# A change to a kernel

A Trainium2 kernel in raw Bass. Each change is traced through the code before it is run; then its result is given, and at the end why.

## The inputs

From the reference program:

~~~python
D_MODEL = 1024
BATCH = 1
SEQ = 512
DEPTH = 1
HEAD_DIM = 64
N_HEADS_NSA = 8
N_KV_NSA = 2
GROUP_NSA = N_HEADS_NSA // N_KV_NSA
N_HEADS_FOX = 8
MIX_WIDTH = (N_HEADS_NSA + N_HEADS_FOX) * HEAD_DIM
NSA_Q_W = N_HEADS_NSA * HEAD_DIM
NSA_KV_W = N_KV_NSA * HEAD_DIM
FOX_W = N_HEADS_FOX * HEAD_DIM
PROJ_SIZES = (NSA_Q_W, NSA_KV_W, NSA_KV_W, NSA_KV_W, NSA_KV_W, NSA_KV_W, NSA_KV_W,
              3 * N_HEADS_NSA, FOX_W, FOX_W, FOX_W, N_HEADS_FOX)
IN_WIDTH = sum(PROJ_SIZES)
D_FF = 2816
D_PLE = 256
ROPE_THETA = 500000.0
ROT_DIM = HEAD_DIM // 4
CMP_BLOCK = 32
CMP_STRIDE = 16
CMP_HIDDEN = 256
SEL_BLOCK = 64
SEL_TOPK = 16
WINDOW = 512
NSA_Q_BLOCK = 32
FOX_Q_BLOCK = 128
FORCED_SCORE = 1e6
EPS = 1e-6
NEG = -1e30
N_META = 16
HGRN_HEADS = 8
HGRN_EXPAND = 128
HGRN_FDIM = HGRN_HEADS * HGRN_EXPAND
HGRN_VDIM = D_MODEL
HGRN_HEAD_V = HGRN_VDIM // HGRN_HEADS
CONV_DIM = D_MODEL
CONV_WIDTH = 3
FFN_CONV_WIDTH = 3
CHUNK = 64
IN_TOTAL = sum(IN_SIZES)
def setup_inputs(seed=0):
    out = dict(first_inputs(seed))
    for name, value in second_inputs(seed + 1).items():
        if name != "x":
            out[name + "_2"] = value
    return out
def setup_inputs(seed=0):
    import zlib
    import numpy as np
    out = dict(_drawn_inputs(seed))
    spreads = {}
    factors = {'q_norm_nsa': 2.757,
     'k_norm_cmp': 3.819,
     'k_norm_slc': 5.796,
     'k_norm_win': 6.628,
     'cmp_pos_k': 8.0,
     'cmp_pos_v': 3.469,
     'ffn2_norm': 3.491,
     'ple_gate_norm': 6.872,
     'ple_norm': 2.844,
     'lb_param_2': 8.0,
     'attn_norm_w_2': 4.246,
     'hgrn_norm_w_2': 61.747,
     'ffn_norm_w_2': 26.692,
     'ffn_conv_b_2': 40.075,
     'final_norm_w_2': 7.79}
    for name, (base, spread) in spreads.items():
        noise = np.random.default_rng([zlib.crc32(name.encode()), seed]).standard_normal(out[name].shape)
        drawn = base * np.exp(spread * noise) if base else spread * noise
        out[name] = jnp.asarray(drawn.astype(out[name].dtype))
    for name, factor in factors.items():
        out[name] = (out[name] * factor).astype(out[name].dtype)
    return out
~~~

## The kernel

This version passes the check below. Parts that the changes do not touch are left out, as marked.

~~~python
from contextlib import ExitStack
import concourse.bass as bass
from concourse import mybir
F32 = mybir.dt.float32
F32R = mybir.dt.float32r
BF16 = mybir.dt.bfloat16
U8 = mybir.dt.uint8
ACT = mybir.ActivationFunctionType
ALU = mybir.AluOpType
AX_X = mybir.AxisListType.X
P = 128
D = 1024
KD = D // P
S = 512
M = 16
T = M + S
TT = S // P
F = 2816
FT = F // P
HD = 64
NH = 8
NKV = 2
DP = 256
CB, CS = 32, 16
NC = (S - CB) // CS + 1
CH = 256
HB = T // 2
UNIT = 2048
UC = UNIT // KD
EPS = 1e-6
NEG = -1e30
VH = 8
HG = VH // 2
LEVELS = 9
QA, KC, GA_C, QF, FL_C = 0, 512, 1280, 1304, 2840
U_QA, U_KC, U_VC, U_KS, U_VS, U_KW, U_VW, U_QF, U_KF, U_VF = 0, 4, 5, 6, 7, 8, 9, 10, 14, 18
U_N = 22
NORMED = [0, 1, 2, 3, 6, 8] + list(range(10, 18))
USQ = [range(0, 6), range(6, 10), range(10, 14)]
ROPED = [4, 0, 1, 2, 3, 6, 8]
# ... lines 41 to 46 left out
W_PLP = W_DN2 + 11
W_PLG = W_PLP + 1
# ... lines 49 to 52 left out
W_END = W_DN3 + 11
GATE_UNIT = W_IN1 + 5
FL0 = 32
C_Q, C_F, C_V, C_G, C_B, C_C, C_X, C_GA, C_GB = [D * n for n in range(9)]
ROWS = [
# ... lines 58 to 63 left out
HEAD_ROWS = ["q_norm_nsa", "k_norm_slc", "k_norm_win", "q_norm_fox", "k_norm_fox", "k_norm_cmp"]
NROWS = [sum(n for _, n in r) for r in ROWS]
NROWS[2] += len(HEAD_ROWS)
def column(name, c=0):
    for t, rows in enumerate(ROWS):
        at = 0
        for n, k in rows:
            if n == name:
                return t, at + c
            at += k
        if t == 2:
            return t, at + HEAD_ROWS.index(name)
    raise KeyError(name)
def raw_count(u):
    return 16 * (u // 2 + 1) + (32 if u >= GATE_UNIT and u % 2 == GATE_UNIT % 2 else 0)
def used_count(u):
    return 1 + 2 * (u + 1) + 6 * sum(u >= w for w in (W_DN1 + 10, W_DN2 + 10, W_PLP, W_DN3 + 10))
NSA_STEPS = [(hh, i, b) for hh in range(4) for i in range(TT) for b in (0, 1, 2)]
FOX_STEPS = [(hh, i, 0) for hh in range(4) for i in range(TT)]
NSA_KEYS = [(b, t, g) for g in range(NKV) for b, t in enumerate((U_KS, U_KW))]
LAG_T, LAG_V, LAG_O = 2, 4, 5
STEPS = 2 * len(NSA_STEPS) + 2 * len(FOX_STEPS)
GATE_OF = (2, 0, 1)
def slot(s):
    return s % 12
def tile0(first):
    return used_count(first - 1) if first else 1
def level_sequence():
    seq, b = [], 0
    for lv in range(-1, LEVELS):
        for n in range(VH):
            seq.append((lv, n, b % 7))
            b += 1
        if 1 << max(lv, 0) < M:
            seq.append((lv, META, 7))
    return seq
def level_updates():
    n, out = 1, {}
    for lv in range(-1, LEVELS):
        for g in range(2):
            n += 2 if 0 <= lv < LEVELS - 1 else 1
            out[lv, g] = n
        if lv < 0:
            n += 1
        elif 1 << lv < M:
            n += 3 if 2 << lv < M else 1
        out[lv, META] = n
    return out
HID_BANK = [2, 3, 6, 7]
META = -1
E_BANK = [7, 0, 1, 2, 3, 4, 7, 0]
LEVEL_SEQ = level_sequence()
LEVEL_UP = level_updates()
LEVEL_CP0 = sum(lv < 7 for lv, _, _ in LEVEL_SEQ)
P2 = 5
N_ROWS = sum(len(r) for r in ROWS) + 2 * len(HEAD_ROWS)
N_CONST = 7
SLAB = 212800
def build(nc, a, out):
    ctx = ExitStack()
    with ctx:
        place = {"end": 0}
        def area(nbytes):
            at = place["end"]
            place["end"] = at + (nbytes + 31) // 32 * 32
            return at
        base = (nc.sbuf_base + 31) // 32 * 32
        ctx.enter_context(nc.sbuf_tensor("slab", [P, SLAB // 4], F32))
        def at(name, shape, off, dt=F32):
            return nc.alloc_sbuf_tensor_at(name, shape, dt, offset=base + off)
        def sb(name, shape, dt=F32):
            n = 1 if dt == U8 else 2 if dt == BF16 else 4
            for x in shape[1:]:
                n *= x
            return at(name, shape, area(n), dt)
        h = sb("h", [P, KD, T])
        XN = area(2 * KD * T * 4)
# ... lines 141 to 145 left out
        TMP = area(4 * T * 4)
        tmp = at("tmp", [P, 4, T], TMP)
# ... lines 148 to 152 left out
        COS = area(2 * S * 4)
# ... lines 154 to 159 left out
        ones1 = sb("ones1", [P, 1])
        epsc = sb("epsc", [P, 1])
        negones = sb("negones", [FL0 + NH, P])
        headsel = sb("headsel", [FL0 + NH, NH])
        forget_b = sb("forget_b", [FL0 + NH, 1])
        std = sb("std", [P, 112])
        rstd = sb("rstd", [P, 112])
        lb = sb("lb", [P, 2, 8])
        lbt = sb("lbt", [P, 4, 8])
        ttm = sb("ttm", [P, 2, VH, 8])
        AR = area(2 * FT * S * 4)
        act_h = at("act_h", [P, FT, S], AR, F32R)
# ... lines 172 to 210 left out
        Q = at("Q", [P, VH, T], AR)
        Fg = at("Fg", [P, VH, T], AR + 16896)
        V = at("V", [P, TT + 1, D], AR + 33792)
        GA = at("GA", [P, KD, T], AR + 54272)
        YB = at("YB", [P, KD, T], AR + 71168)
        K = at("K", [P, VH, T], XN)
        Ad = at("Ad", [P, VH, S], XN + 16896)
        Am = sb("Am", [M, VH, M])
        Amx = at("Amx", [M, 2, S], COS)
        Tev = at("Tev", [P, 4224], AR + 16896)
# ... lines 221 to 224 left out
        ps = ctx.enter_context(nc.psum_tensor("ps", [P, 8, 512], F32))
        def sem(name):
            return ctx.enter_context(nc.semaphore(name))
# ... lines 228 to 254 left out
        sig_done = sem("sig_done"); p2_step = sem("p2_step"); p2_free = sem("p2_free")
        lev_cp = sem("lev_cp"); hsq = sem("hsq"); hssq = sem("hssq"); hstd = sem("hstd"); hrstd = sem("hrstd")
        hrb = sem("hrb"); h2_step = sem("h2_step")
        vev = sem("vev"); k_ready = sem("k_ready"); az = sem("az")
        lev_mm = sem("lev_mm"); lev_sel = sem("lev_sel"); lev_up = sem("lev_up"); lev_k = sem("lev_k")
        amx_mm = sem("amx_mm"); amx_cp = sem("amx_cp"); o2_mm = sem("o2_mm"); o2_cp = sem("o2_cp")
        fT = sem("fT"); fsq = sem("fsq"); fstd = sem("fstd"); frstd = sem("frstd"); f_ready = sem("f_ready")
        block = ctx.enter_context(nc.Block())
        def col(name, c=0, n=1):
            t, r = column(name, c)
            return cols[:, t, r:r + n]
        def w_view(buf, slot, kt):
            return buf[:, slot, :].rearrange("p (k n) -> p k n", k=kt)
        WHOLE = [(M, S, 0)]
        BOTH = [(0, HB, 0), (HB, HB, 1)]
        CONV = [(M - 4, 258, 0), (M + 254, 258, 1)]
        def pairs(buf, lo_, hi_, w, g=None):
            x = buf if g is None else buf[:, HG * g:HG * (g + 1)]
            return x[:, :, lo_:hi_].rearrange("p n (b e w) -> p n b e w", e=2, w=w)
        def block_decays(lv, g):
            if lv == 0:
                return pairs(Fg, M, T, 1, g)[:, :, :, :, 0]
            n = VH * (S >> lv)
            return (Tod if lv % 2 else Tev)[:, 0:n].rearrange("p (n b e) -> p n b e", n=VH, e=2)[:, HG * g:HG * (g + 1)]
        def q_update(lv, g):
            q2 = pairs(Q, M, T, 1 << lv, g)[:, :, :, 1, :]
            return q2, block_decays(lv, g)[:, :, :, 0].unsqueeze(3).to_broadcast([P, HG, S >> lv + 1, 1 << lv])
        def k_update(lv, g):
            k2 = pairs(K, M, T, 1 << lv, g)[:, :, :, 0, :]
            return k2, block_decays(lv, g)[:, :, :, 1].unsqueeze(3).to_broadcast([P, HG, S >> lv + 1, 1 << lv])
        SSQ, RB = 5, 6
        def rb_view(whole):
            return ps[:, RB, :] if whole else ps[:, RB:RB + 2, 0:HB]
        def halves(ap):
            return ap.rearrange("p (a b) -> p a b", a=2)
        @block.sync
        def _(sp):
            def const(dst, src):
                sp.dma_start(dst, src).then_inc(const_in, 16)
# ... lines 294 to 323 left out
            def load(u, slot, kt, src):
                sp.wait_ge(lo_ready, u - 1)
                sp.dma_start(w_view(raw, slot, kt), src).then_inc(raw_in[slot], 16)
            def col_unit(name):
                w = a[name][0].rearrange("(k p) n -> p k n", p=P)
                return lambda c: w[:, :, bass.ds(c, UC)]
            def up(first, wa, wb):
                wa, wb = col_unit(wa), col_unit(wb) if isinstance(wb, str) else wb
                s = first % 2
                with sp.Fori(1 if first == 0 else 0, F // UC) as i:
                    load(first + 2 * i, s, KD, wa(i * UC))
                    load(first + 2 * i + 1, 1 - s, KD, wb(i * UC))
            def down(first, name):
                w = a[name][0].rearrange("(u k p) n -> p u k n", p=P, k=2)
                s = first % 2
                load(first, s, 2, w[:, 0])
                with sp.Fori(0, 5) as i:
                    for e in range(2):
                        load(first + 1 + 2 * i + e, (s + 1 + e) % 2, 2, w[:, bass.ds(2 * i + 1 + e, 1)].rearrange("p u k n -> p (u k) n"))
            def square(first, name):
                w = col_unit(name)
                s = first % 2
                with sp.Fori(0, 2) as i:
                    for e in range(2):
                        load(first + 2 * i + e, (s + e) % 2, KD, w((2 * i + e) * UC))
# ... lines 349 to 358 left out
            sp.wait_ge(lo_ready, GATE_UNIT - 1)
            for c0, c1, col0 in ((0, FL0, GA_C), (FL0, FL0 + NH, FL_C), (FL0 + NH, P, 0)):
                sp.dma_start(gslot[:, :, c0:c1], gate_w[:, :, col0:col0 + c1 - c0]).then_inc(raw_in[1 - s], 16)
            with sp.Fori(0, 3) as i:
                for e in range(2):
# ... lines 364 to 377 left out
            s = W_IN2 % 2
            for n, (c0, c1) in enumerate(((C_Q, C_F), (C_G, C_GA), (C_C, C_X), (C_B, C_GB))):
                with sp.Fori(0, 4) as i:
                    load(W_IN2 + 8 * n + 2 * i, s, KD, w(c0 + i * UC))
                    load(W_IN2 + 8 * n + 2 * i + 1, 1 - s, KD, w(c1 + i * UC))
            with sp.Fori(0, 2) as i:
# ... lines 384 to 396 left out
        def _(pool):
            nc.gpsimd.memset(ones1[:], 1.0).then_inc(setup, 1)
            nc.gpsimd.memset(epsc[:], EPS).then_inc(setup, 1)
            nc.gpsimd.memset(negones[:], -1.0).then_inc(setup, 1)
            pool.wait_ge(ident_in, 16)
# ... lines 402 to 404 left out
            def lo(u, slot, n=UNIT):
                pool.wait_ge(hi_ready, u + 1)
                nc.gpsimd.tensor_tensor(wlo[:, slot, 0:n], raw[:, slot, 0:n], whi[:, slot, 0:n].bitcast(F32),
                                        ALU.subtract).then_inc(lo_ready, 1)
            def lo_run(u0, u1):
                s = u0 % 2
                with pool.Fori(0, (u1 - u0) // 2) as i:
                    for e in range(2):
                        lo(u0 + 2 * i + e, (s + e) % 2)
                if (u1 - u0) % 2:
                    lo(u1 - 1, (u1 - 1) % 2)
# ... lines 416 to 419 left out
            def k_lo_of(n, half, src, hi_part, lo_part):
                for e in range(2):
                    pool.wait_ge(k_hi, n + 2)
                    nc.gpsimd.tensor_tensor(lo_part[e * HD:(e + 1) * HD], src, hi_part[half * HD:(half + 1) * HD].bitcast(F32),
                                            ALU.subtract).then_inc(k_lo, 1)
                    pool.wait_ge(k_lo, n + e + 1)
# ... lines 426 to 450 left out
        def _(act):
            def hi(u, slot, landed, used=None, n=UNIT):
                act.wait_ge(raw_in[slot], landed)
                if used is not None:
                    act.wait_ge(tiles_done, used)
                nc.scalar.activation(whi[:, slot, 0:n], raw[:, slot, 0:n], ACT.Copy).then_inc(hi_ready, 1)
            def hi_pair(first, i, at=0):
                for e in (1, 2):
                    u = first + at + e
                    if u < W_END:
                        hi(u + 2 * i, u % 2, raw_count(u) + 16 * i, tile0(first) + 2 * (at + e - 1) + 4 * i)
            def hi_one(u, n=UNIT):
                if u < W_END:
                    hi(u, u % 2, raw_count(u), used_count(u - 2) if u >= 2 else None, n)
            def squares(m, ready, src, c0):
                for n in range(KD):
                    act.wait_ge(*ready(n))
                    if n >= 4:
                        act.wait_ge(sq_added, (KD - 1) * m + n - 3)
                    nc.scalar.activation(tmp[:, n % 3 if n else 3, c0:T], src(n), ACT.Square).then_inc(sq_ready, 1)
                act.wait_ge(ssq_done, m + 1)
                first = 1 if c0 else 0
                nc.scalar.activation(std[:, first:5], ps[:, SSQ, first:5], ACT.Sqrt, bias=epsc[:, 0:1],
                                     scale=1.0 / D).then_inc(std_ready, 1)
            def norm(m, v, w, x_only, between=None):
                c0 = M if x_only else 0
                squares(m, lambda n: (h_ready, KD * w + n + 1), lambda n: h[:, n, c0:T], c0)
                if between is not None:
                    between()
                for n in range(KD):
                    act.wait_ge(normed, KD * v + n + 1)
                    nc.scalar.activation(xh[:, n, c0:T], tmp[:, n % 4, c0:T], ACT.Copy).then_inc(xh_ready, 1)
            def ffn_up(g, first, conv=False):
                with act.Fori(0, F // UC) as i:
# ... lines 485 to 501 left out
            def ffn_down(first):
                with act.Fori(0, 5) as i:
                    hi_pair(first, i)
                hi_one(first + 11)
            def square(first):
                with act.Fori(0, 2) as i:
                    hi_pair(first, i)
# ... lines 509 to 512 left out
            def small_vectors():
                hi_one(0)
                for t in range(3):
                    act.wait_ge(colsT, t + 1)
                    nc.scalar.activation(cols[:, t, 0:NROWS[t]], ps[:, t, 0:NROWS[t]], ACT.Copy).then_inc(cols_ready, 1)
                act.wait_ge(tiles_done, 1)
                nc.scalar.activation(h[:, :, 0:M], ps[:, 3, 0:KD * M].rearrange("p (n m) -> p n m", n=KD), ACT.Copy).then_inc(meta_ready, 1)
# ... lines 520 to 540 left out
            for i in range(3):
# ... lines 542 to 546 left out
                for n in USQ[i]:
                    if n >= 4:
                        act.wait_ge(ussq, n - 3)
                    nc.scalar.activation(tmp[:, n % 4, 0:S], uT[:, NORMED[n], :], ACT.Square).then_inc(usq, 1)
            act.wait_ge(ussq, len(NORMED))
            nc.scalar.activation(std[:, 0:112], ps[:, 7, 0:112], ACT.Sqrt, bias=epsc[:, 0:1], scale=1.0 / HD).then_inc(ustd, 1)
            for n, t in enumerate((U_VC, U_KC)):
                if t == U_KC:
# ... lines 555 to 566 left out
            act.wait_ge(fl_step, 1)
            nc.scalar.activation(flg[0][:], flg[1][:], ACT.Ln, bias=1.0).then_inc(fl_step, 1)
            act.wait_ge(rope_step, 3 * len(ROPED))
            act.wait_ge(unorm, len(NORMED))
# ... lines 571 to 583 left out
            act.wait_ge(cmp_mm, 3)
            nc.scalar.activation(kcsq[:], ps[:, 6, 256:320], ACT.Square).then_inc(cmp_sq, 1)
            nc.scalar.activation(vcmp[:], ps[0:32, 6, 320:448].rearrange("p (g d) -> p g d", g=NKV), ACT.Copy).then_inc(cmp_sq, 1)
            act.wait_ge(cmp_mm, 4)
            nc.scalar.activation(kcr[:], ps[:, 6, 448:512], ACT.Sqrt, bias=epsc[:, 0:1], scale=1.0 / HD).then_inc(cmp_sq, 1)
            for n in range(6):
                act.wait_ge(vtr, n + 1)
# ... lines 591 to 594 left out
            def attention(n0, steps, t_q, fox):
                NS = len(steps)
                def stage(e, tile):
                    d = slice(e * HD, (e + 1) * HD)
                    nc.scalar.activation(qs[d, e:e + 1, :], uT[d, bass.ds(t_q + tile, 1), :], ACT.Copy).then_inc(q_hi, 1)
# ... lines 600 to 603 left out
                with act.Fori(0, 2) as it:
                    s0 = n0 + NS * it
                    for s in range(NS + LAG_T):
                        if s < NS:
# ... lines 608 to 610 left out
                            if s >= 3:
                                act.wait_ge(trans_done, s0 + s - 2)
                            nc.scalar.activation(prob[:, s % 3, 0:n], ps[:, s % 3, 0:n], ACT.Exp, bias=stat[:, 0, slot(s):slot(s) + 1],
                                                 accum_out=stat[:, 1, slot(s):slot(s) + 1]).then_inc(exp_done, 1)
                            if s == NS - 1 or steps[s + 1][0] != hh:
# ... lines 616 to 634 left out
            for n in range(2 * TT):
                if n:
                    act.wait_ge(osq_done, n)
                nc.scalar.activation(osq[:], otok[:, n // 2, n % 2 * S:(n % 2 + 1) * S], ACT.Square,
                                     accum_out=rstd[:, n:n + 1]).then_inc(osq_done, 1)
            act.wait_ge(osq_done, 8)
            nc.scalar.activation(std[:, 0:8], rstd[:, 0:8], ACT.Sqrt, bias=epsc[:, 0:1], scale=1.0 / S).then_inc(ostd, 1)
            for n in range(KD):
                act.wait_ge(otr, n + 1)
                if n >= 4:
                    act.wait_ge(xl_ready, 2 * KD + n - 3)
                gain = col("out_norm_nsa", n) if n < 4 else col("out_norm_fox", n - 4)
                nc.scalar.activation(tmp[:, n % 4, M:T], ps[:, 4 + n % 4, :], ACT.Copy, scale=gain).then_inc(normed, 1)
                act.wait_ge(normed, 2 * KD + n + 1)
                nc.scalar.activation(xh[:, n, M:T], tmp[:, n % 4, M:T], ACT.Copy).then_inc(xh_ready, 1)
# ... lines 650 to 657 left out
            def embedding_out():
                for n in range(KD):
                    act.wait_ge(tiles_done, tile0(W_PLP) + n + 1)
                    nc.scalar.activation(eT[:, n, :], ps[:, E_BANK[n], :], ACT.Copy).then_inc(e_ready, 1)
# ... lines 662 to 666 left out
                if i:
                    hi_pair(W_PLG, i)
                for j in range(4):
                    act.wait_ge(tiles_done, tile0(W_PLG) + 4 * i + j + 1)
                    nc.scalar.activation(gateT[:, 4 * i + j, :], ps[:, j, :], ACT.Sigmoid).then_inc(gate_ready, 1)
            norm(5, 5, 4, False)
            for n in range(4):
                with act.Fori(0, 4) as i:
                    t0 = tile0(W_IN2) + 16 * n + 4 * i
                    hi_pair(W_IN2, i, 8 * n)
                    act.wait_ge(p2_free, P2 + 16 * n + 4 * i)
                    for j in range(4):
                        if (n == 2 and j >= 2) or (n == 3 and j < 2):
                            continue
                        act.wait_ge(tiles_done, t0 + j + 1)
                        nc.scalar.activation(halves(tmp[:, j, :]), ps[:, 2 * j:2 * j + 2, 0:HB],
                                             ACT.Copy if n == 2 else ACT.Sigmoid).then_inc(sig_done, 1)
            for i in range(2):
                hi_pair(W_IN2, i, 32)
                for e in range(2):
                    act.wait_ge(tiles_done, used_count(W_IN2 + 32 + 2 * i + e))
                    nc.scalar.activation(V[:, :, (2 * i + e) * UC:(2 * i + e + 1) * UC],
                                         ps[:, 3 * e:3 * e + 3, :].rearrange("p b c -> p (b c)")[:, 0:5 * UC].rearrange("p (i c) -> p i c", i=5),
                                         ACT.Copy).then_inc(vev, 1)
            for idx, (lv, n, bank) in enumerate(LEVEL_SEQ):
                if lv >= 7:
                    act.wait_ge(lev_mm, idx + 1)
                    w = 256 if lv == 7 else 512
                    dst = Tod[:, 64 + n * 256:64 + (n + 1) * 256] if lv == 7 else Tev[:, 128 + n * 512:128 + (n + 1) * 512]
                    nc.scalar.activation(dst, ps[:, bank, 0:w], ACT.Copy).then_inc(lev_cp, 1)
            for n in range(VH + 1):
                if n < VH:
                    act.wait_ge(amx_mm, n + 1)
                    if n >= 2:
                        act.wait_ge(o2_mm, n - 1)
                    nc.scalar.activation(Amx[:, n % 2, :], ps[0:M, n % 2, :], ACT.Copy).then_inc(amx_cp, 1)
                if n:
                    act.wait_ge(o2_mm, n)
                    nc.scalar.activation(Q[:, n - 1, M:T], ps[:, 2 + (n - 1) % 2, :], ACT.Copy).then_inc(o2_cp, 1)
            nc.scalar.activation(Q[:, :, 0:M], ps[:, 4, 0:VH * M].rearrange("p (n m) -> p n m", n=VH), ACT.Copy).then_inc(o2_cp, 1)
            act.wait_ge(o2_cp, VH + 1)
            for n in range(VH):
                if n >= 4:
                    act.wait_ge(hssq, n - 3)
                nc.scalar.activation(tmp[:, n % 4, :], Q[:, n, :], ACT.Square).then_inc(hsq, 1)
            act.wait_ge(hssq, VH)
            nc.scalar.activation(std[:, 0:40], ps[:, 5, 0:40], ACT.Sqrt, bias=epsc[:, 0:1], scale=1.0 / P).then_inc(hstd, 1)
            for n in range(VH):
                act.wait_ge(normed, 6 * KD + n + 1)
                nc.scalar.activation(xh[:, n, :], tmp[:, n % 4, :], ACT.Copy).then_inc(xh_ready, 1)
            square(W_OUT2)
            norm(6, 7, 5, False)
            ffn_up(2, W_UP3, conv=True)
            ffn_down(W_DN3)
            for i in range(TT):
                for e in range(2):
                    n = 2 * i + e
                    act.wait_ge(fT, n + 1)
                    if n:
                        act.wait_ge(fsq, n)
                    nc.scalar.activation(tmp[:, 0, 0:S], ps[:, n, :], ACT.Square, accum_out=rstd[:, n:n + 1]).then_inc(fsq, 1)
            act.wait_ge(fsum, 1)
            nc.scalar.activation(std[:, 0:TT], std[:, 8:8 + TT], ACT.Sqrt, bias=epsc[:, 0:1], scale=1.0 / D).then_inc(fstd, 1)
        @block.vector
        def _(dve):
            def split_lo(v, n, c0):
                dve.wait_ge(xh_ready, KD * v + n + 1)
                nc.vector.tensor_tensor(xl[:, n, c0:T], tmp[:, n % 4, c0:T], xh[:, n, c0:T].bitcast(F32),
                                        ALU.subtract).then_inc(xl_ready, 1)
            def add_square(m, n, c0):
                dve.wait_ge(sq_ready, KD * m + n + 1)
                if n > 1:
                    dve.wait_ge(sq_added, (KD - 1) * m + n - 1)
                nc.vector.tensor_tensor(tmp[:, 3, c0:T], tmp[:, 3, c0:T], tmp[:, n % 3, c0:T], ALU.add).then_inc(sq_added, 1)
            def updates(m, x_only, update):
                c0 = M if x_only else 0
                for n in range(KD):
                    update(n)
                    if n > 1:
                        add_square(m, n - 1, c0)
                add_square(m, KD - 1, c0)
            def rsqrt(m, first):
                dve.wait_ge(std_ready, m + 1)
                nc.vector.reciprocal(rstd[:, first:5], std[:, first:5]).then_inc(rstd_ready, 1)
            def norm(m, v, gain, x_only):
                c0 = M if x_only else 0
                rsqrt(m, 1 if x_only else 0)
                dve.wait_ge(rb_done, m + 1)
                for n in range(KD):
# ... lines 756 to 763 left out
                    if n:
                        split_lo(v, n - 1, c0)
                split_lo(v, KD - 1, c0)
            def ffn_up(g, first, conv=False):
                with dve.Fori(0, F // UC) as i:
# ... lines 769 to 782 left out
                    for j in range(2):
# ... lines 784 to 788 left out
                        nc.vector.tensor_tensor(act_l[:, bass.ds(2 * i + j, 1), :], tmp[:, 2 + j:3 + j, 0:S],
                                                act_h[:, bass.ds(2 * i + j, 1), :].bitcast(F32),
                                                ALU.subtract).then_inc(actl_done, 1)
            def ffn_down(first, scale, m=None, between=None):
                def add(n):
                    if between is not None:
                        between(n)
                    dve.wait_ge(tiles_done, used_count(first + 9) + n + 1)
                    nc.vector.scalar_tensor_tensor(h[:, n, M:T], ps[:, (n + 5) % 8, :], scale, h[:, n, M:T],
                                                   ALU.mult, ALU.add).then_inc(h_ready, 1)
                if m is None:
                    for n in range(KD):
                        add(n)
                else:
                    updates(m, True, add)
# ... lines 804 to 825 left out
            def rope(n):
                t = ROPED[n]
                if t in NORMED:
                    dve.wait_ge(unorm, NORMED.index(t) + 1)
                nc.vector.tensor_tensor(tmp[:, n % 2, 0:S], uT[:, t, :], cosb[:], ALU.mult).then_inc(rope_step, 1)
                dve.wait_ge(urot, n + 1)
                nc.vector.tensor_tensor(tmp[:, 2 + n % 2, 0:S], ps[:, 4 + n % 2, :], sinb[:], ALU.mult).then_inc(rope_step, 1)
                dve.wait_ge(rope_step, 3 * n + 2)
                nc.vector.tensor_tensor(uT[:, t, :], tmp[:, n % 2, 0:S], tmp[:, 2 + n % 2, 0:S], ALU.add).then_inc(rope_step, 1)
            def head_norm(n):
                t = NORMED[n]
                gain = col("q_norm_nsa" if t < 4 else "k_norm_slc" if t == U_KS else "k_norm_win" if t == U_KW
                           else "q_norm_fox" if t < U_KF else "k_norm_fox")
                dve.wait_ge(urb, n + 1)
                nc.vector.scalar_tensor_tensor(uT[:, t, :], uT[:, t, :], gain, ps[:, n % 2, :], ALU.mult, ALU.mult).then_inc(unorm, 1)
# ... lines 841 to 843 left out
            dve.wait_ge(ustd, 1)
            nc.vector.reciprocal(rstd[:, 0:112], std[:, 0:112]).then_inc(urstd, 1)
            dve.wait_ge(q_scaled, 2)
            for n in range(6):
# ... lines 848 to 867 left out
            dve.wait_ge(fl_v, 3)
            nc.vector.tensor_tensor_scan(cum[:], ones1[0:8, 0:1].to_broadcast([8, S]), flg[1][:], 0.0,
                                         ALU.mult, ALU.add).then_inc(fl_v, 1)
            dve.wait_ge(fl_v, 4)
# ... lines 872 to 885 left out
            def attention(n0, steps, fox):
                NS = len(steps)
                def stage(e, tile):
                    for f in range(2):
                        nc.vector.tensor_copy(kfox[f * HD:(f + 1) * HD, e:e + 1, 0, :],
                                              uT[e * HD:(e + 1) * HD, bass.ds(U_KF + tile, 1), :]).then_inc(k_hi, 1)
# ... lines 892 to 894 left out
                with dve.Fori(0, 2) as it:
# ... lines 896 to 900 left out
                    for s in range(NS + LAG_O):
# ... lines 902 to 909 left out
                        if s >= LAG_O:
                            q = s - LAG_O
                            hh, i, b = steps[q]
                            GS = 2 if fox else 3
# ... lines 914 to 935 left out
            dve.wait_ge(ostd, 1)
            nc.vector.reciprocal(rstd[:, 0:8], std[:, 0:8]).then_inc(orstd, 1)
            dve.wait_ge(orstd, 1)
            for n in range(2 * TT):
# ... lines 940 to 943 left out
            def add_attention(n):
                dve.wait_ge(tiles_done, tile0(W_OUT1) + n + 1)
                nc.vector.tensor_tensor(h[:, n, M:T], h[:, n, M:T], ps[:, n % 4, :], ALU.add).then_inc(h_ready, 1)
# ... lines 947 to 949 left out
            def split_p(n):
                e = n - 4
                if 0 <= e < 2:
                    dve.wait_ge(ph_ready, e + 1)
                    nc.vector.tensor_tensor(p_l[:, e, :], ps[:, 5 + e, :], p_h[:, e, :].bitcast(F32), ALU.subtract).then_inc(pl_ready, 1)
# ... lines 955 to 961 left out
            def add_embedding(n):
                t = eT[:, n, :]
                dve.wait_ge(gate_ready, n + 1)
                dve.wait_ge(e_step, KD + n if n else KD)
                nc.vector.tensor_tensor(t, t, gateT[:, n, :], ALU.mult).then_inc(e_step, 1)
                dve.wait_ge(e_step, KD + n + 1)
                nc.vector.tensor_tensor(h[:, n, M:T], h[:, n, M:T], t, ALU.add).then_inc(h_ready, 1)
            updates(5, False, add_embedding)
            norm(5, 5, "attn_norm_w_2", False)
            def bank2(j):
                return ps[:, 2 * j:2 * j + 2, 0:HB]
            def tile_of(buf, i, j):
                return buf[:, bass.ds(2 * i + j, 1), :].rearrange("p a (b c) -> p (a b) c", b=2)
# ... lines 975 to 1024 left out
            def link(ins):
                up_n[0] += 1
                ins.then_inc(lev_up, 1)
                dve.wait_ge(lev_up, up_n[0])
            link(nc.vector.tensor_scalar(K[:], Fg[:], -1.0, 1.0, ALU.mult, ALU.add))
            nc.vector.memset(Am[:], 0.0).then_inc(az, 1)
            dve.wait_ge(az, 2)
            idx = 0
            def select(lv, last):
                nonlocal idx
                while True:
# ... lines 1036 to 1038 left out
                    if lv < 7 and n == META:
                        nc.vector.copy_predicated(Am[:], levelmask[0:M, lv + 1, 0:M].unsqueeze(1).to_broadcast([M, VH, M]),
                                                  ps[0:M, bank, 0:VH * M].rearrange("p (n m) -> p n m", n=VH)).then_inc(lev_sel, 1)
                    elif lv < 7:
                        nc.vector.copy_predicated(Ad[:, n, :].rearrange("p (i t) -> p i t", i=TT),
# ... lines 1044 to 1047 left out
            for lv in range(-1, LEVELS):
                H = 1 << max(lv, 0)
                nb = S // (2 * H)
                for g in range(2):
# ... lines 1052 to 1055 left out
                    else:
                        q2, decay = q_update(lv, g)
                        link(nc.vector.tensor_tensor(q2, q2, decay, ALU.mult))
                        if lv < LEVELS - 1:
                            if lv:
                                dve.wait_ge(lev_k, 2 * lv)
                            tot = block_decays(lv, g)
                            nxt = (Tev if lv % 2 else Tod)[:, 0:VH * nb].rearrange("p (n b) -> p n b", n=VH)[:, heads]
                            link(nc.vector.tensor_tensor(nxt, tot[:, :, :, 0], tot[:, :, :, 1], ALU.mult))
                    assert up_n[0] == LEVEL_UP[lv, g]
# ... lines 1066 to 1070 left out
                else:
# ... lines 1072 to 1074 left out
                    mk = pairs(K, 0, M, H)[:, :, :, 0, :]
                    link(nc.vector.tensor_tensor(mk, mk, mt[:, :, :, 1].unsqueeze(3).to_broadcast([P, VH, mb, H]), ALU.mult))
                    if 2 * H < M:
                        mq = pairs(Q, 0, M, H)[:, :, :, 1, :]
                        link(nc.vector.tensor_tensor(mq, mq, mt[:, :, :, 0].unsqueeze(3).to_broadcast([P, VH, mb, H]), ALU.mult))
                        link(nc.vector.tensor_tensor(ttm[:, (lv + 1) % 2, :, 0:mb], mt[:, :, :, 0], mt[:, :, :, 1], ALU.mult))
                assert up_n[0] == LEVEL_UP[lv, META]
            dve.wait_ge(hstd, 1)
            nc.vector.reciprocal(rstd[:, 0:40], std[:, 0:40]).then_inc(hrstd, 1)
            for n in range(KD):
                t = halves(tmp[:, n % 4, :])
# ... lines 1086 to 1098 left out
            def add_mixed(n):
                dve.wait_ge(tiles_done, tile0(W_OUT2) + n + 1)
                nc.vector.tensor_tensor(halves(h[:, n, :]), halves(h[:, n, :]), bank2(n % 4), ALU.add).then_inc(h_ready, 1)
# ... lines 1102 to 1106 left out
            sums = rstd[:, 0:2 * TT].rearrange("p (i e) -> p i e", e=2)
            nc.vector.tensor_tensor(std[:, 8:8 + TT], sums[:, :, 0], sums[:, :, 1], ALU.add).then_inc(fsum, 1)
            dve.wait_ge(fstd, 1)
            nc.vector.reciprocal(rstd[:, 8:8 + TT], std[:, 0:TT]).then_inc(frstd, 1)
            dve.wait_ge(frstd, 1)
            dve.wait_ge(gain_in, 16)
# ... lines 1113 to 1117 left out
        def _(pe):
            mm = nc.tensor.matmul
            def tile_mm(j, e, slot, xs, splits, banks, ready=None):
                wh, wl = w_view(whi, slot, KD), w_view(wlo, slot, KD)
                for k in range(KD):
                    if ready is not None:
                        pe.wait_ge(xl_ready, KD * ready + k + 1)
                    for q, (w, x) in enumerate(((wh, xs[0]), (wl, xs[0]), (wh, xs[1]))):
                        for c0, n, b in splits:
                            last = mm(ps[:, j * banks + b, 0:n], w[:, k, e * P:(e + 1) * P], x[:, k, c0:c0 + n],
                                      start=(k == 0 and q == 0), stop=(k == KD - 1 and q == 2))
                last.then_inc(tiles_done, 1)
            X = (xh, xl)
            def pair(u, p, free, ready=None, banks=1, splits=(WHOLE, WHOLE), between=None):
                for half in range(2):
                    if half and between is not None:
                        between()
                    pe.wait_ge(lo_ready, u + half + 1)
                    for e in range(2):
                        j = 2 * half + e
                        if free is not None:
                            free(j)
                        tile_mm(j, e, (p + half) % 2, X, splits[half], banks, ready if j == 0 else None)
            def norm_stats(m, x_only):
                norm_sums(m, x_only)
                norm_spread(m, x_only)
            def norm_sums(m, x_only):
                c0s = [0] * (not x_only) + [M + i * P for i in range(TT)]
                f = 1 if x_only else 0
                pe.wait_ge(sq_added, (KD - 1) * (m + 1))
                for i, c0 in enumerate(c0s):
                    last = mm(ps[:, SSQ, f + i:f + i + 1], tmp[:, 3, c0:c0 + P], ones1[:], start=True, stop=True)
                last.then_inc(ssq_done, 1)
            def norm_spread(m, x_only):
                pe.wait_ge(rstd_ready, m + 1)
                spread(lambda i: rstd[:, i:i + 1], x_only, RB).then_inc(rb_done, 1)
# ... lines 1154 to 1173 left out
                def step(i, free, ready=None):
                    pair(first + 2 * i, s, free, ready, banks, splits)
                step(0, None, v)
                with pe.Fori(1, F // UC) as i:
                    def free(j):
                        if j < 2:
                            pe.wait_ge(conv_in if conv else gate_done, (0 if conv else FT * g) + 2 * i + j - 1)
                        else:
                            pe.wait_ge(prod_done, FT * g + 2 * i + j - 3)
# ... lines 1183 to 1206 left out
            def square(first, v, ready, w, banks=1, splits=(WHOLE, WHOLE)):
                for i in range(2):
                    pair(first + 2 * i, first % 2,
                         (lambda j: pe.wait_ge(ready, w + j + 1)) if i else None, v if i == 0 else None, banks, splits)
# ... lines 1211 to 1256 left out
            def turned(n):
                t = ROPED[n]
                if t in NORMED:
                    pe.wait_ge(unorm, NORMED.index(t) + 1)
                if n >= 2:
                    pe.wait_ge(rope_step, 3 * n - 4)
                mm(ps[:, 4 + n % 2, :], rot[:], uT[:, t, :], start=True, stop=True).then_inc(urot, 1)
            def head_spread(n):
                if n >= 2:
                    pe.wait_ge(unorm, n - 1)
                for i in range(TT):
                    for e in range(2):
                        c = 28 * i + 2 * n + e
                        last = mm(ps[e * HD:(e + 1) * HD, n % 2, i * P:(i + 1) * P], rstd[:, c:c + 1].to_broadcast([P, HD]), ident[:],
                                  start=True, stop=True)
                last.then_inc(urb, 1)
            def hidden(n):
                kind = 1 - n
                pe.wait_ge(blk_ready, 2 * (n + 1))
                for mt in range(2):
                    q = 2 * n + mt
                    for kt in range(16):
                        last = mm(ps[:, HID_BANK[q], 0:NKV * NC], w1[:, kind, kt, mt * P:(mt + 1) * P], blk[:, kind, kt, :, 0:NC],
                                  start=(kt == 0), stop=(kt == 15))
                    last.then_inc(hid_mm, 1)
# ... lines 1282 to 1317 left out
            def attention(n0, steps, fox):
                NS = len(steps)
# ... lines 1320 to 1415 left out
                def step(i, ready):
                    pair(W_IN2 + 8 * n + 2 * i, s, lambda j: pe.wait_ge(p2_free, P2 + 16 * n + 4 * i - 4 + need[j]), ready, 2, (BOTH, BOTH))
# ... lines 1418 to 1424 left out
            for u in range(4):
# ... lines 1426 to 1430 left out
                for g in range(TT + 1):
                    c0 = 0 if g == 0 else M + (g - 1) * P
                    for k in range(KD):
                        for q, (w, x) in enumerate(((wh, xh), (wl, xh), (wh, xl))):
                            last = mm(ps[:, 3 * (u % 2) + g // 2, g % 2 * UC:(g % 2 + 1) * UC], x[:, k, c0:c0 + P], w[:, k, :],
                                      start=(k == 0 and q == 0), stop=(k == KD - 1 and q == 2))
                last.then_inc(tiles_done, 2)
            pe.wait_ge(vev, 4)
            last_user = {}
            for idx, (lv, n, bank) in enumerate(LEVEL_SEQ):
                pe.wait_ge(lev_up, 1 if lv < 0 else LEVEL_UP[lv - 1, META if n == META else n // HG])
                if lv > 0 and n != META:
                    pe.wait_ge(lev_k, 2 * (lv - 1) + n // HG + 1)
                if bank in last_user:
                    was, at_lv = last_user[bank]
                    if at_lv < 7:
                        pe.wait_ge(lev_sel, was + 1)
                    else:
                        pe.wait_ge(lev_cp, was + 1 - LEVEL_CP0)
                last_user[bank] = (idx, lv)
                xc = lambda i, k=1: slice(M + i * P, M + (i + k) * P)
                if n == META:
                    for m in range(VH):
                        last = mm(ps[0:M, bank, m * M:(m + 1) * M], K[:, m, 0:M], Q[:, m, 0:M], start=True, stop=True)
                elif lv < 7:
                    for i in range(TT):
                        last = mm(ps[:, bank, i * P:(i + 1) * P], K[:, n, xc(i)], Q[:, n, xc(i)], start=True, stop=True)
                elif lv == 7:
                    for i in range(2):
                        last = mm(ps[:, bank, i * P:(i + 1) * P], K[:, n, xc(2 * i)], Q[:, n, xc(2 * i + 1)], start=True, stop=True)
                else:
                    for i in range(2):
                        last = mm(ps[:, bank, i * 2 * P:(i + 1) * 2 * P], K[:, n, xc(i)], Q[:, n, xc(2, 2)], start=True, stop=True)
                last.then_inc(lev_mm, 1)
            pe.wait_ge(lev_up, LEVEL_UP[LEVELS - 1, META])
            pe.wait_ge(lev_cp, 2 * VH)
            pe.wait_ge(lev_sel, LEVEL_CP0)
            def meta_scores(n):
                if n >= 2:
                    pe.wait_ge(amx_cp, n - 1)
                mm(ps[0:M, n % 2, :], K[:, n, 0:M], Q[:, n, M:T], start=True, stop=True).then_inc(amx_mm, 1)
            meta_scores(0)
            for n in range(VH):
                f = slice(n * P, (n + 1) * P)
                if n + 1 < VH:
                    meta_scores(n + 1)
                if n >= 2:
                    pe.wait_ge(o2_cp, n - 1)
                o = ps[:, 2 + n % 2, :]
                for i in range(TT):
                    mm(o[:, i * P:(i + 1) * P], V[:, 1 + i, f], Ad[:, n, i * P:(i + 1) * P], start=(i == 0), stop=False, skip_group_check=True)
                for i in range(2):
                    mm(o[:, (2 * i + 1) * P:(2 * i + 2) * P], V[:, 1 + 2 * i, f], Tod[:, 64 + n * 256 + i * P:64 + n * 256 + (i + 1) * P],
                       start=False, stop=False, skip_group_check=True)
                for i in range(2):
                    mm(o[:, 2 * P:4 * P], V[:, 1 + i, f], Tev[:, 128 + n * 512 + i * 256:128 + n * 512 + (i + 1) * 256],
                       start=False, stop=False, skip_group_check=True)
                pe.wait_ge(amx_cp, n + 1)
                mm(o, V[0:M, 0, f], Amx[:, n % 2, :], start=False, stop=True, skip_group_check=True)
                mm(ps[:, 4, n * M:(n + 1) * M], V[0:M, 0, f], Am[:, n, :], start=True, stop=True).then_inc(o2_mm, 1)
            for n in range(VH):
                pe.wait_ge(hsq, n + 1)
                for i in range(TT + 1):
                    c0 = 0 if i == 0 else M + (i - 1) * P
                    last = mm(ps[:, 5, n * 5 + i:n * 5 + i + 1], tmp[:, n % 4, c0:c0 + P], ones1[:], start=True, stop=True)
                last.then_inc(hssq, 1)
            pe.wait_ge(hrstd, 1)
            for n in range(VH):
                if n >= 2:
                    pe.wait_ge(h2_step, 2 * (n - 2) + 1)
                spread(lambda i: rstd[:, n * 5 + i:n * 5 + i + 1], False, 6 if n % 2 == 0 else 2).then_inc(hrb, 1)
            pe.wait_ge(h2_step, 2 * VH)
            square(W_OUT2, 6, h_ready, 5 * KD, 2, (BOTH, BOTH))
            norm_stats(6, False)
            ffn_up(2, 7, W_UP3, conv=True)
            ffn_down(2, W_DN3)
            for i in range(TT):
                for e in range(2):
                    n = 2 * i + e
                    pe.wait_ge(h_ready, 7 * KD)
                    for c in range(4):
                        last = nc.tensor.transpose(ps[:, n, c * P:(c + 1) * P], h[:, 4 * e + c, M + i * P:M + (i + 1) * P], ident[:])
                    last.then_inc(fT, 1)
_IN = ["x", "p", "ffn1_norm", "ffn1_wg", "ffn1_wu", "ffn1_wd", "mix_norm", "w_in", "b_forget", "q_norm_nsa",
       "k_norm_cmp", "k_norm_slc", "k_norm_win", "cmp_pos_k", "cmp_pos_v", "cmp_k_w1", "cmp_k_w2", "cmp_v_w1",
       "cmp_v_w2", "q_norm_fox", "k_norm_fox", "out_norm_nsa", "out_norm_fox", "w_out", "ffn2_norm", "ffn2_wg",
       "ffn2_wu", "ffn2_wd", "ple_gate_norm", "ple_w_gate", "ple_w_proj", "ple_norm", "meta_tokens_2",
       "lb_param_2", "attn_norm_w_2", "w_in_2", "hgrn_norm_w_2", "conv_w_2", "w_out_2", "ffn_norm_w_2", "w_up_2",
       "ffn_conv_w_2", "ffn_conv_b_2", "w_down_2", "final_norm_w_2"]
def constants():
    import numpy as np
    f = np.float32
    r = np.arange(P)
    out = {"k_ident": np.eye(P, dtype=f)}
    out["k_causal"] = np.where(r[None, :] > r[:, None], f(NEG), f(0))
    out["k_headones"] = (r[:, None] // HD == r[None, :] // HD).astype(f)
    rot_dim = HD // 4
    half = rot_dim // 2
    turn = np.zeros((P, P), f)
    cos, sin = np.ones((P, S), f), np.zeros((P, S), f)
    inv = (500000.0 ** (-np.arange(0, rot_dim, 2, dtype=np.float64) / rot_dim)).astype(f)
    ang = (np.arange(S, dtype=f)[None, :] * inv[:, None]).astype(f)
    for b in range(0, P, HD):
        for j in range(half):
            turn[b + half + j, b + j] = -1.0
# ... lines 1536 to 1553 left out
def kernel(**inputs):
# ... lines 1555 to 1559 left out
    for name, v in [(n, inputs[n]) for n in _IN] + list(constants().items()):
        v = np.ascontiguousarray(v)
        arrays["in_" + name] = v
        a[name] = nc.dram_tensor("in_" + name, v.shape, mybir.dt.from_np(v.dtype), kind="ExternalInput").ap()
    out = nc.dram_tensor("out", (1, S, D), F32, kind="ExternalOutput").ap()
# ... lines 1565 to 1567 left out
~~~

## The check

Each version is built for the chip and then run in the instruction-level simulator with its race detector on. The run must end, and the outputs must be finite and agree with the reference within bounds. A version can fail by a data race, a semaphore race, a deadlock, NaN or inf, wrong values, a read of memory that it has not written, or a refusal by the build. The simulator fills memory that was never written with NaN and refuses most reads of bytes that still belong to an earlier tile.

## Change 1, to the kernel above

~~~diff
--- before.py
+++ after.py
@@ -703,14 +703,11 @@
                 if n:
                     act.wait_ge(o2_mm, n)
                     nc.scalar.activation(Q[:, n - 1, M:T], ps[:, 2 + (n - 1) % 2, :], ACT.Copy).then_inc(o2_cp, 1)
-            nc.scalar.activation(Q[:, :, 0:M], ps[:, 4, 0:VH * M].rearrange("p (n m) -> p n m", n=VH), ACT.Copy).then_inc(o2_cp, 1)
-            act.wait_ge(o2_cp, VH + 1)
-            for n in range(VH):
-                if n >= 4:
-                    act.wait_ge(hssq, n - 3)
-                nc.scalar.activation(tmp[:, n % 4, :], Q[:, n, :], ACT.Square).then_inc(hsq, 1)
+                    nc.scalar.activation(Q[:, n - 1, 0:M], ps[:, 4 + (n - 1) % 2, 0:M], ACT.Copy).then_inc(o2_cp, 1)
+                    act.wait_ge(o2_cp, 2 * n)
+                    nc.scalar.activation(K[:, n - 1, :], Q[:, n - 1, :], ACT.Square).then_inc(hsq, 1)
             act.wait_ge(hssq, VH)
-            nc.scalar.activation(std[:, 0:40], ps[:, 5, 0:40], ACT.Sqrt, bias=epsc[:, 0:1], scale=1.0 / P).then_inc(hstd, 1)
+            nc.scalar.activation(std[:, 0:40], ps[:, 6, 0:40], ACT.Sqrt, bias=epsc[:, 0:1], scale=1.0 / P).then_inc(hstd, 1)
             for n in range(VH):
                 act.wait_ge(normed, 6 * KD + n + 1)
                 nc.scalar.activation(xh[:, n, :], tmp[:, n % 4, :], ACT.Copy).then_inc(xh_ready, 1)
@@ -1469,13 +1466,19 @@
                 if n >= 2:
                     pe.wait_ge(amx_cp, n - 1)
                 mm(ps[0:M, n % 2, :], K[:, n, 0:M], Q[:, n, M:T], start=True, stop=True).then_inc(amx_mm, 1)
+            def head_sums(n):
+                pe.wait_ge(hsq, n + 1)
+                for i in range(TT + 1):
+                    c0 = 0 if i == 0 else M + (i - 1) * P
+                    last = mm(ps[:, 6, n * 5 + i:n * 5 + i + 1], K[:, n, c0:c0 + P], ones1[:], start=True, stop=True)
+                last.then_inc(hssq, 1)
             meta_scores(0)
             for n in range(VH):
                 f = slice(n * P, (n + 1) * P)
                 if n + 1 < VH:
                     meta_scores(n + 1)
                 if n >= 2:
-                    pe.wait_ge(o2_cp, n - 1)
+                    pe.wait_ge(o2_cp, 2 * (n - 1))
                 o = ps[:, 2 + n % 2, :]
                 for i in range(TT):
                     mm(o[:, i * P:(i + 1) * P], V[:, 1 + i, f], Ad[:, n, i * P:(i + 1) * P], start=(i == 0), stop=False, skip_group_check=True)
@@ -1487,13 +1490,10 @@
                        start=False, stop=False, skip_group_check=True)
                 pe.wait_ge(amx_cp, n + 1)
                 mm(o, V[0:M, 0, f], Amx[:, n % 2, :], start=False, stop=True, skip_group_check=True)
-                mm(ps[:, 4, n * M:(n + 1) * M], V[0:M, 0, f], Am[:, n, :], start=True, stop=True).then_inc(o2_mm, 1)
-            for n in range(VH):
-                pe.wait_ge(hsq, n + 1)
-                for i in range(TT + 1):
-                    c0 = 0 if i == 0 else M + (i - 1) * P
-                    last = mm(ps[:, 5, n * 5 + i:n * 5 + i + 1], tmp[:, n % 4, c0:c0 + P], ones1[:], start=True, stop=True)
-                last.then_inc(hssq, 1)
+                mm(ps[:, 4 + n % 2, 0:M], V[0:M, 0, f], Am[:, n, :], start=True, stop=True).then_inc(o2_mm, 1)
+                if n:
+                    head_sums(n - 1)
+            head_sums(VH - 1)
             pe.wait_ge(hrstd, 1)
             for n in range(VH):
                 if n >= 2:
~~~

### Trace

1. Hunks in order.
- Scalar queue, head loop: the single `Q[:, :, 0:M]` copy from bank 4 becomes one copy per head from bank `4 + (n - 1) % 2`, and `o2_cp` now rises by two per head.
- Same hunk: the squares move into the loop and write `K[:, n - 1, :]` instead of `tmp`. The `hssq, n - 3` waits go, and the Sqrt reads bank 6 instead of bank 5.
- Tensor queue: new `head_sums(n)` waits `hsq`, reads `K` and writes bank 6 columns `5n..5n+4`.
- The `o2_cp` wait becomes `2 * (n - 1)`.
- The meta-output matmul writes bank `4 + n % 2`, columns 0:16. The `head_sums` calls are interleaved one head late, and the old sums loop goes.

2. Semaphore counts on the scalar side.
- At n=1 the two copies make `o2_cp` 1 and 2, and `act.wait_ge(o2_cp, 2 * n)` asks for 2. At n=4 the total is 8 and the wait is 8. At n=8 the total is 16 and the wait is 16.
- Only this queue increments `o2_cp` in printed lines. Each wait asks for the whole count issued so far, so both copies of the head are complete before the Square reads `Q[:, n - 1, :]`. The same-engine read after write is therefore guarded by a semaphore.

3. Does the loop deadlock? The run by hand:
- Tensor n=0: `meta_scores(0)` and `meta_scores(1)` need no `amx_cp`. The queue waits `amx_cp` 1, which scalar n=0 gives, and `o2_mm` becomes 1.
- Scalar n=1: `amx_mm` 2 is met and `amx_cp` becomes 2. It waits `o2_mm` 1, copies, squares, and `hsq` becomes 1.
- Tensor n=1: `meta_scores(2)` needs `amx_cp` 1. The queue waits `amx_cp` 2, `o2_mm` becomes 2, and `head_sums(0)` waits `hsq` 1. This is met without anything later from tensor.
- Tensor n=4: `meta_scores(5)` needs `amx_cp` 4 and the next wait is `o2_cp` 6, which scalar n=3 gives. It then needs `amx_cp` 5, from scalar n=4 before its `o2_mm` 4 wait. After `o2_mm` 5, `head_sums(3)` needs `hsq` 4, from scalar n=4, which needs only `o2_mm` 4.
- Tensor n=7: `o2_cp` 12, `amx_cp` 8, `o2_mm` 8, then `head_sums(6)` with `hsq` 7. The final `head_sums(7)` needs `hsq` 8 from scalar n=8, which needs `o2_mm` 8, already incremented.
- Scalar then waits `hssq` 8, which is the count of eight calls. No cycle exists.

4. Banks 2 to 5. Head n writes banks `2 + n % 2` and `4 + n % 2`, last read for head n-2.
- For heads 0..n-2 both copies give 2(n-1) increments, exactly the new wait: n=2 asks 2, n=7 asks 12. It stands before the first write to either bank.
- Scalar reads the opposite parity meanwhile. The Trainium skill's PSUM page makes the hazard one of bank and quadrant, and different banks are safe.
- The read of head n-1 waits `o2_mm` n, attached to the meta-output matmul. That is the last matmul of the head, and the skill states that matmuls complete in program order, so the `o` group is complete too.

5. Is the first use of banks 5 and 6 free of level readers? Both appear in `b % 7`. The queue waits `lev_cp, 2 * VH` and `lev_sel, LEVEL_CP0` before `meta_scores(0)`, which covers every evacuation. Closed.

6. Does another group disturb bank 6 during the loop? Heads use 0/1, 2/3 and 4/5 only. Each sum is one complete `start=True, stop=True` matmul on its own column. A later start clears bits, not data, so columns 0..39 survive. All 40 are written before the Sqrt reads `0:40`, and `hssq` 8 orders that.

7. The later spread writes bank 6 for even n (it may also take bank 7). Can it hit the Sqrt's read? The tensor queue waits `hrstd, 1`. That comes from the reciprocal after `hstd, 1`, which the Sqrt raises on completion. Closed. The odd banks 2 and 3 were last read by the `Q` copies, complete at `o2_cp` 16, before the Sqrt.

8. Who still needs `K[:, n - 1, :]` when the Square overwrites it?
- Level matmuls and `meta_scores(n - 1)` are earlier on the tensor queue than the matmul giving `o2_mm` n, so their reads are complete.
- Later calls read other heads: `meta_scores(n + 1)` reads `K[:, n + 1, 0:M]`, whose Square comes only after `o2_mm` n+2.
- Earlier writers: vector links are covered by `LEVEL_UP[LEVELS - 1, META]`. The `lev_k` updates are covered at level 8 by waits up to 2*7+1+1 = 16, where level 7 is the last whose update is needed. The lines that raise `lev_k` are left out. The existing tensor reads at level 8 depend on the same updates.

9. `K` sits at offset `XN` and takes 8*528*4 = 16896 bytes, half of the area, and `Ad` takes the other half. `xh` and `xl` live there in lines left out, so the question is whether an `xh` write can overtake `head_sums`.
- Scalar waits `hssq, VH` before Sqrt and before any `xh[:, n, :]` copy. All eight heads' reads of `K` are then finished.
- `split_lo` writes `xl` only after `xh_ready`, later still. If `xh` is the other half, over `Ad`, its reads by the `o` groups are also complete at that point. Closed for either placement.
- The squares fill exactly `K[:, n, 0:528]`, and `head_sums` reads 0:128 and 16+128i up to 528, all written.

10. `Q` hazards. `Q[:, n - 1, M:T]` is last read by `meta_scores(n - 1)` and `0:M` by META-level matmuls, both before `o2_mm` n. Vector's `Q` links precede the final `lev_up` wait. The vector lines that consume `Q` are partly left out, but they follow `dve.wait_ge(hstd, 1)`, and Sqrt follows `o2_cp` 16 on its queue.

11. Removed waits and `tmp`. The old `hssq, n - 3` waits protected four rotating `tmp` slots. Each head now has its own `K` slice, so no reuse remains. In the printed order vector's first `tmp` writes after the levels come behind `hstd`, and the squares no longer touch `tmp`.

12. Legality and values. The Square goes SBUF to SBUF in F32. The matmul takes F32 `K` as `[128,128]` against `ones1`, the same kinds as `tmp` had. The meta output is 128 by 16 in a bank and the copy is `[P, 16]` on both sides. The sums are over the same squares, in the same columns `n*5+i`, with the same `1.0 / P` scale. No allocation is added.

13. Weighing: no fault was found. The riskiest new access is the Square into `K[:, n - 1, :]`, over a matmul operand and over storage shared with the split inputs. `act.wait_ge(o2_mm, n)` closes its front, and `act.wait_ge(hssq, VH)` closes its back. Left-out vector lines around the head normalisation are the small remaining doubt. The forecast is that the version passes.

Verdict before the run: it passes the check (chance of passing: 94 in 100).

### Result

The version passed the check.

## Why change 1 passed

A near version failed with a data race:

~~~text
RaceCondition: Single-core race (core 0)
WRITE(tmp_55) without proper synchronization with prior op READ(Tod_128) which is PE instruction #9420, but this WRITE is only synchronized with PE instructions through #9414.
Prior Instruction I-11099 :  PE Matmult out=[dt.float32@ps_set+1664:[[4096, 128], [1, 128]]] in=[dt.float32@Tod_128_set+320:[[2112, 128], [1, 128]], dt.float32@V_120_set+1152:[[5120, 128], [1, 128]]] start_tensor_calc=False stop_tensor_calc=False tile_size=(128, 128) tile_position=(0, 0) 
[cut]
~~~

From that version to this one:

~~~diff
--- before.py
+++ after.py
@@ -706,7 +706,5 @@
                     nc.scalar.activation(Q[:, n - 1, 0:M], ps[:, 4 + (n - 1) % 2, 0:M], ACT.Copy).then_inc(o2_cp, 1)
                     act.wait_ge(o2_cp, 2 * n)
-                    if n >= 5:
-                        act.wait_ge(hssq, n - 4)
-                    nc.scalar.activation(tmp[:, (n - 1) % 4, :], Q[:, n - 1, :], ACT.Square).then_inc(hsq, 1)
+                    nc.scalar.activation(K[:, n - 1, :], Q[:, n - 1, :], ACT.Square).then_inc(hsq, 1)
             act.wait_ge(hssq, VH)
             nc.scalar.activation(std[:, 0:40], ps[:, 6, 0:40], ACT.Sqrt, bias=epsc[:, 0:1], scale=1.0 / P).then_inc(hstd, 1)
@@ -1473,5 +1471,5 @@
                 for i in range(TT + 1):
                     c0 = 0 if i == 0 else M + (i - 1) * P
-                    last = mm(ps[:, 6, n * 5 + i:n * 5 + i + 1], tmp[:, n % 4, c0:c0 + P], ones1[:], start=True, stop=True)
+                    last = mm(ps[:, 6, n * 5 + i:n * 5 + i + 1], K[:, n, c0:c0 + P], ones1[:], start=True, stop=True)
                 last.then_inc(hssq, 1)
             meta_scores(0)
~~~

The open point was where the per-head Square may write while the tensor queue still works on later heads. `K[:, n - 1, :]` is safe: its last matmul readers, the level products and `meta_scores(n - 1)`, come before the matmul that raises `o2_mm` to n, and `act.wait_ge(o2_mm, n)` stands ahead of the Square. Later heads read other slices of `K`. `act.wait_ge(hssq, VH)` holds later `xh` writes behind all sums.

The near version squared into `tmp`. Its message pairs `WRITE(tmp_55)` with `READ(Tod_128)`, so `Tod` shares bytes with `tmp`. The placement is left out, but the row of 2112 floats equals 4 * 528.

The offsets name the reader. `Tod`+320 is 64 + 1 * 256, `V`+1152 is 1024 + 128, and `ps`+1664 is bank 3, column 128: head 1, i = 0. After head 0's last matmul the queue issues `meta_scores(2)`, four `Ad` matmuls, then this one, six further on, which fits #9414 and #9420. The write is likely head 0's Square, ordered only by `o2_mm` 1.

In the kernel before change 1 all squares followed `o2_mm` 8, after every `Tod` read. The rule comes from the message and the code: a write needs a wait covering every reader of the shared bytes, not just its own head's.

The trace in hindsight. The forecast was right. Step 8 decided it, with step 9 for the end of `K`'s use.

Two statements are false. Step 3, "which needs only `o2_mm` 4": scalar n=4 also waits `amx_mm` 5, met by `meta_scores(4)` in tensor trip 3, so no cycle follows. Step 9, "`Ad` takes the other half": `Ad` takes 8 * 512 * 4 = 16384 bytes of a 16896-byte half.

Step 11 says the squares no longer touch `tmp` but misses why that matters, the live `Tod` in the same bytes. Steps 8, 9 and 10 rested partly on left-out lines: the raising of `lev_k`, the place of `xh` and `xl`, and the vector consumers of `Q`. The pass settles those doubts for the simulator; no chip run is given.

To carry over. When a late stage is moved into an earlier loop, check that its scratch buffer shares no bytes with an operand that later trips still read. A per-trip completion wait covers only readers issued up to that trip.
